# A change to a kernel

A Trainium2 kernel in Tile. Each change is traced through the code before it is run; then its result is given, and at the end why.

## The inputs

From the reference program:

~~~python
D_MODEL = 1024
BATCH = 1
SEQ = 4096
DEPTH = 1
N_META = 16
D_MIX = D_MODEL
HEAD_DIM = 64
D_FOX = D_MIX // 2
D_RWKV = D_MIX - D_FOX
H_FOX = D_FOX // HEAD_DIM
H_RWKV = D_RWKV // HEAD_DIM
RANK_W = 64
RANK_A = 64
Q_BLOCK = 128
NORM_EPS = 1e-6
GN_EPS = 64e-5
NEG_INF = -1e30
FOX_SIZES = (D_FOX, D_FOX, D_FOX, H_FOX, D_FOX)
RWKV_SIZES = (D_RWKV, D_RWKV, D_RWKV, RANK_W, RANK_A, D_RWKV)
D_FOX_IN = sum(FOX_SIZES)
D_RWKV_IN = sum(RWKV_SIZES)
D_IN = D_FOX_IN + D_RWKV_IN
D_SHIFT = 3 * D_RWKV + RANK_W + RANK_A
kernel_name = "hymba_fox_rwkv7_hybrid_block"
_drawn_inputs = setup_inputs
def setup_inputs(seed: int = 0) -> dict:
    key = jax.random.key(seed)
    ks = jax.random.split(key, 20)
    nrm = jax.random.normal
    x = nrm(ks[0], (BATCH, SEQ, D_MODEL), jnp.float32)
    meta = nrm(ks[1], (N_META, D_MODEL), jnp.float32)
    norm_w = 1.0 + 0.1 * nrm(ks[2], (DEPTH, D_MODEL), jnp.float32)
    w_in = nrm(ks[3], (DEPTH, D_MODEL, D_IN), jnp.float32) * D_MODEL ** -0.5
    b_f = jax.random.uniform(ks[4], (DEPTH, H_FOX), jnp.float32, 1.0, 5.0)
    mu_shift = jax.random.uniform(ks[5], (DEPTH, D_SHIFT), jnp.float32)
    w0 = jax.random.uniform(ks[6], (DEPTH, D_RWKV), jnp.float32, -7.0, -1.0)
    w_up = 0.5 * nrm(ks[7], (DEPTH, RANK_W, D_RWKV), jnp.float32) * RANK_W ** -0.5
    a0 = 0.5 * nrm(ks[8], (DEPTH, D_RWKV), jnp.float32)
    a_up = 0.5 * nrm(ks[9], (DEPTH, RANK_A, D_RWKV), jnp.float32) * RANK_A ** -0.5
    k_k = 0.85 + 0.05 * nrm(ks[10], (DEPTH, D_RWKV), jnp.float32)
    k_a = 1.0 + 0.05 * nrm(ks[11], (DEPTH, D_RWKV), jnp.float32)
    r_k = 0.1 * nrm(ks[12], (DEPTH, H_RWKV, HEAD_DIM), jnp.float32)
    gn_w = 1.0 + 0.1 * nrm(ks[13], (DEPTH, D_RWKV), jnp.float32)
    gn_b = 0.02 * nrm(ks[14], (DEPTH, D_RWKV), jnp.float32)
    w_out = nrm(ks[15], (DEPTH, D_MIX, D_MODEL), jnp.float32) * D_MIX ** -0.5
    final_norm_w = 1.0 + 0.1 * nrm(ks[16], (D_MODEL,), jnp.float32)
    return {"x": x, "meta": meta, "norm_w": norm_w, "w_in": w_in, "b_f": b_f,
            "mu_shift": mu_shift, "w0": w0, "w_up": w_up, "a0": a0, "a_up": a_up,
            "k_k": k_k, "k_a": k_a, "r_k": r_k, "gn_w": gn_w, "gn_b": gn_b,
            "w_out": w_out, "final_norm_w": final_norm_w}
def setup_inputs(seed=0):
    import zlib
    import numpy as np
    out = dict(_drawn_inputs(seed))
    spreads = {}
    factors = {'w_up': 7.347, 'gn_b': 7.808}
    for name, (base, spread) in spreads.items():
        noise = np.random.default_rng([zlib.crc32(name.encode()), seed]).standard_normal(out[name].shape)
        drawn = base * np.exp(spread * noise) if base else spread * noise
        out[name] = __import__('jax').numpy.asarray(drawn.astype(out[name].dtype))
    for name, factor in factors.items():
        out[name] = (out[name] * factor).astype(out[name].dtype)
    return out
~~~

## The kernel

This version passes the check below. Parts that the changes do not touch are left out, as marked.

~~~python
import math
from contextlib import ExitStack
import concourse.bass as bass
import concourse.tile as tile
from concourse import mybir
from concourse._compat import with_exitstack
F32 = mybir.dt.float32
F32R = mybir.dt.float32r
F16 = mybir.dt.float16
BF16 = mybir.dt.bfloat16
AF = mybir.ActivationFunctionType
ALU = mybir.AluOpType
PSUM = bass.MemoryType.PSUM
DRAM = bass.MemoryType.DRAM
P = 128
D = 1024
KT = D // P
N_META = 16
HD = 64
NB = 256
C = 32
KAPPA = math.exp(-0.5)
NORM_EPS = 1e-6
GN_EPS = 64e-5
D_FOX = 512
COL_Q, COL_K, COL_V, COL_FL, COL_ZF = 0, 512, 1024, 1536, 1544
COL_R = 2056
COL_ZR = COL_R + 3 * 512 + 128
NRG = 13
U_SCALE = 2.0 ** 10
W_SCALE = 2.0 ** 15
UNSCALE = 1.0 / (U_SCALE * W_SCALE)
QK_SCALE = 2.0 ** 10
PR = (300000, 290000, 295000, 100000)
DBG = False
P_SHIFT = 15 * math.log(2.0)
@with_exitstack
def hymba_kernel(ctx: ExitStack, tc, x, meta, norm_w, w_in, b_f, mu_shift, w0, w_up, a0, a_up,
                 k_k, k_a, r_k, gn_w, gn_b, w_out, final_norm_w, out, stop_after=None):
    nc = tc.nc
    SEQ = x.shape[0]
    T = SEQ + N_META
    NFULL = SEQ // NB
    NT = SEQ // P
    TP = SEQ + P
    V, A, G, PE, SP = nc.vector, nc.scalar, nc.gpsimd, nc.tensor, nc.sync
    def mm(o, l, r, start=True, stop=True):
        PE.matmul(o, lhsT=l, rhs=r, start=start, stop=stop)
    def bc(ap, shape):
        return ap.to_broadcast(shape)
    const = ctx.enter_context(tc.tile_pool(name="const", bufs=1))
    dram = ctx.enter_context(tc.tile_pool(name="dram", bufs=1, space=DRAM))
    NBLK = NFULL + 1
    u_d = [dram.tile([P, 2, KT, NB], F16, name=f"u_d{b}") for b in range(NBLK)]
    yr_d = dram.tile([4, P, TP], F32, name="yr_d")
    ident = const.tile([P, P], F32, name="ident")
    G.memset(ident, 1.0)
    G.affine_select(out=ident, in_=ident, pattern=[[-1, P]], compare_op=ALU.is_equal, fill=0.0,
                    base=0, channel_multiplier=1)
    tri = const.tile([P, P], F32, name="tri")
    G.memset(tri, 1.0)
    G.affine_select(out=tri, in_=tri, pattern=[[1, P]], compare_op=ALU.is_ge, fill=0.0,
                    base=0, channel_multiplier=-1)
    onesb = const.tile([P, 2], BF16, name="onesb")
    G.memset(onesb, 1.0)
    blk = const.tile([P, P], F32, name="blk")
# ... lines 67 to 69 left out
    epsv = const.tile([P, 2], F32, name="epsv")
    G.memset(epsv[:, 0:1], GN_EPS)
    G.memset(epsv[:, 1:2], P_SHIFT)
    half = const.tile([P, 2], F32, name="half")
    G.memset(half[:, 0:1], -0.5)
    G.memset(half[:, 1:2], 0.5)
    nw = const.tile([P, KT], F32, name="nw")
    SP.dma_start(nw, norm_w[0].rearrange("(k p) -> p k", p=P))
    def prep_weights(pools, ranges, WU, n_out, nb_out=None, width=P):
        wpool, wps, eng = pools
        off = 0
        pieces = []
        for (c0, ncol) in ranges:
            if pieces and sum(m for (_, m) in pieces[-1][1]) + ncol <= width:
                pieces[-1][1].append((c0, ncol))
            else:
                pieces.append((off, [(c0, ncol)]))
            off += ncol
        for (off, cols) in pieces:
            n = sum(m for (_, m) in cols)
            ng = -(-n // P)
            g0 = off // P
            wst = wpool.tile([P, KT, width], F32, tag="wst", name="wst")
            a = 0
            for (c0, m) in cols:
                SP.dma_start(wst[:, :, a:a + m], w_in[0, :, c0:c0 + m].rearrange("(k p) n -> p k n", p=P))
                a += m
            eng.tensor_tensor(out=wst[:, :, :n], in0=wst[:, :, :n],
                              in1=bc(nw.unsqueeze(2), [P, KT, n]), op=ALU.mult)
            sq = WU[:, 1, :, off:off + n].bitcast(BF16)
            A.activation(sq, wst[:, :, :n], AF.Square)
            pss = wps.tile([P, 2], F32, tag="in", name="pss")
            for g in range(ng):
                m = min(P, n - g * P)
                for kt in range(KT):
                    mm(pss[:m, g:g + 1], sq[:, kt, g * P:g * P + m], onesb[:, 0:1], kt == 0, kt == KT - 1)
            ss = wpool.tile([P, 2], F32, tag="ss", name="ss")
            sc = wpool.tile([P, 2], F32, tag="sc", name="sc")
            if n < ng * P:
                V.memset(ss, 1.0)
            for g in range(ng):
                m = min(P, n - g * P)
                V.tensor_scalar(out=ss[:m, g:g + 1], in0=pss[:m, g:g + 1], scalar1=1e-30, scalar2=None,
                                op0=ALU.add)
            no = n_out[:, g0:g0 + ng]
            G.tensor_tensor(out=sc[:, :ng], in0=ss[:, :ng], in1=bc(half[:, 0:1], [P, ng]), op=ALU.pow)
            G.tensor_tensor(out=no, in0=ss[:, :ng], in1=bc(half[:, 1:2], [P, ng]), op=ALU.pow)
            psb = wps.tile([P, 256], F32, tag="in", name="psb")
            for g in range(ng):
                m = min(P, n - g * P)
                mm(psb[:, g * P:g * P + m], bc(sc[:, g:g + 1], [P, P]), ident[:, :m])
            V.scalar_tensor_tensor(out=wst[:, :, :n], in0=wst[:, :, :n], scalar=W_SCALE,
                                   in1=bc(psb[:, :n].unsqueeze(1), [P, KT, n]),
                                   op0=ALU.mult, op1=ALU.mult)
            A.activation(WU[:, 0, :, off:off + n], wst[:, :, :n], AF.Copy)
            V.tensor_tensor(out=WU[:, 1, :, off:off + n], in0=wst[:, :, :n], in1=WU[:, 0, :, off:off + n],
                            op=ALU.subtract)
            if nb_out is not None:
                psn = wps.tile([P, 256], F32, tag="in", name="psn")
                for g in range(ng):
                    m = min(P, n - g * P)
                    mm(psn[:, g * P:g * P + m], bc(n_out[:, g0 + g:g0 + g + 1], [P, P]), ident[:, :m])
                V.tensor_copy(nb_out[:, off:off + n], psn[:, :n])
    blocks = [(b, b * NB, NB) for b in range(NFULL)] + [(NFULL, SEQ, N_META)]
    def h_rows(t0, n):
        res = []
        if t0 < N_META:
            k = min(n, N_META - t0)
            res.append((0, k, meta[t0:t0 + k, :]))
        a = max(t0, N_META)
        if a < t0 + n:
            res.append((a - t0, t0 + n - a, x[a - N_META:t0 + n - N_META, :]))
        return res
    NJ = NT + 1
    q_d = [dram.tile([2, P, TP], F16, name=f"q_d{p}") for p in range(4)]
    k_d = [dram.tile([2, P, TP], F16, name=f"k_d{p}") for p in range(4)]
    v_d = [dram.tile([2, TP, P], F16, name=f"v_d{p}") for p in range(4)]
    zf_d = [dram.tile([TP, P], F32, name=f"zf_d{p}") for p in range(4)]
    zr_d = dram.tile([4, P, TP], F32, name="zr_d")
    c_d = dram.tile([8, TP], F32, name="c_d")
    yf_d = dram.tile([SEQ, D_FOX], F32, name="yf_d")
    p_d = dram.tile([NRG, P, TP], F32, name="p_d")
    blk2h = const.tile([P, 2], F32, name="blk2h")
# ... lines 153 to 155 left out
    scs = const.tile([P, 4, 2, 2], F32, name="scs")
    with ExitStack() as rs:
        wr = rs.enter_context(tc.tile_pool(name="wr", bufs=1))
        wp = rs.enter_context(tc.tile_pool(name="wp", bufs=8))
        fi = rs.enter_context(tc.tile_pool(name="fi", bufs=2))
        prj = rs.enter_context(tc.tile_pool(name="prj", bufs=2))
        ps_in = rs.enter_context(tc.tile_pool(name="ps_in", bufs=2, space=PSUM))
        ps_mm = rs.enter_context(tc.tile_pool(name="ps_mm", bufs=2, space=PSUM))
        ps_sx = rs.enter_context(tc.tile_pool(name="ps_sx", bufs=1, space=PSUM))
        ps_chz = rs.enter_context(tc.tile_pool(name="ps_chz", bufs=1, space=PSUM))
        ps_ch = rs.enter_context(tc.tile_pool(name="ps_ch", bufs=1, space=PSUM))
        ps_y = rs.enter_context(tc.tile_pool(name="ps_y", bufs=1, space=PSUM))
        nR = wr.tile([P, 14], F32, name="nR")
        s1 = wr.tile([P, 14], F32, name="s1")
        s2 = wr.tile([P, 14], F32, name="s2")
        muT = wr.tile([P, NRG], F32, name="muT")
        SP.dma_start(muT, mu_shift[0].rearrange("(g p) -> p g", p=P))
        def pvec(ap, nm):
            t = wr.tile([P, 4], F32, name=nm)
            SP.dma_start(t, ap.rearrange("(g p) -> p g", p=P))
            return t
# ... lines 177 to 182 left out
        G.tensor_scalar(out=a0T, in0=a0T, scalar1=0.5, scalar2=None, op0=ALU.mult)
        ka1 = wr.tile([P, 4], F32, name="ka1")
        ka2 = wr.tile([P, 4], F32, name="ka2")
        G.tensor_scalar(out=ka1, in0=kaT, scalar1=0.5, scalar2=None, op0=ALU.mult)
        G.tensor_scalar(out=ka2, in0=kaT, scalar1=-0.5, scalar2=1.0, op0=ALU.mult, op1=ALU.add)
        wup = wr.tile([65, 512], F32, name="wup")
        SP.dma_start(wup[0:64, :], w_up[0])
        SP.dma_start(wup[64:65, :], w0)
        aup = wr.tile([P, 512], F32, name="aup")
        SP.dma_start(aup[64:128, :], a_up[0])
        j64 = wr.tile([P, P], F32, name="j64")
        G.tensor_scalar(out=j64, in0=blk, scalar1=1.0 / HD, scalar2=None, op0=ALU.mult)
        cm = wr.tile([P, P], F32, name="cm")
        G.tensor_tensor(out=cm, in0=ident, in1=j64, op=ALU.subtract)
        mtri = wr.tile([P, P], F32, name="mtri")
# ... lines 198 to 202 left out
        mask = wr.tile([P, 64], F32, name="mask")
# ... lines 204 to 212 left out
        xinit = wr.tile([P, 8, C], F32, name="xinit")
# ... lines 214 to 218 left out
        S = wr.tile([P, 4, HD], F32, name="S0")
        V.memset(S, 0.0)
        wunit = lambda: wp.tile([P, 2, KT, 256], F16, tag="w", name="wu")
        with ExitStack() as st0:
            xp = st0.enter_context(tc.tile_pool(name="xp", bufs=2))
            wprep = st0.enter_context(tc.tile_pool(name="wprep", bufs=2))
            def make_u(bi):
                b, t0, n = blocks[bi]
                u = xp.tile([P, 2, KT, NB], F16, tag="u", name="u")
                for s in range(-(-n // P)):
                    m = min(P, n - s * P)
                    xt = xp.tile([P, D], F32, tag="xt", name="xt", bufs=3)
# ... lines 231 to 234 left out
                    xs = xp.tile([P, 2, D], F16, tag="xs", name="xs")
                    ss = xp.tile([P, 1], F32, tag="xss", name="xss")
                    rst = xp.tile([P, 1], F32, tag="xrs", name="xrs")
# ... lines 238 to 249 left out
            make_u(0)
            wR = []
            for j in range(7):
                n = min(256, NRG * P - j * 256)
                wR.append(wunit())
                g = slice(2 * j, 2 * j + n // P)
                prep_weights((wprep, ps_in, G), [(COL_R + 256 * j, n)], wR[j], nR[:, g], width=256)
                V.tensor_scalar(out=nR[:, g], in0=nR[:, g], scalar1=UNSCALE, scalar2=None, op0=ALU.mult)
                V.tensor_tensor(out=s2[:, g], in0=nR[:, g], in1=muT[:, g], op=ALU.mult)
                V.tensor_tensor(out=s1[:, g], in0=nR[:, g], in1=s2[:, g], op=ALU.subtract)
                if j == 0:
                    make_u(1)
            for bi in range(2, NBLK):
                make_u(bi)
        big = rs.enter_context(tc.tile_pool(name="big", bufs=2))
        tmpp = rs.enter_context(tc.tile_pool(name="tmpp", bufs=1))
        if DBG: tc.print_pool_usage_by_space(bass.MemoryType.SB)
        def load_u(bi):
            b, t0, n = blocks[bi]
            if n < NB:
                return u_tail
            u = fi.tile([P, 2, KT, NB], F16, tag="u", name="fu")
            SP.dma_start(u, u_d[b])
            return u
        u_tail = wr.tile([P, 2, KT, C], F16, name="u_tail")
        SP.dma_start(u_tail, u_d[NFULL][:, :, :, :C])
        phases = [[0, 1]] + [[b] for b in range(2, NFULL - 2)] + [[NFULL - 2, NFULL - 1, NFULL]]
        cars = [None] * 7
        width = [NB if n == NB else C for (_, _, n) in blocks]
        def in_proj(bi, u, j):
            t0, n = blocks[bi][1], width[bi]
            m = 1 if j == 6 else 2
            g = slice(2 * j, 2 * j + m)
            ps = ps_in.tile([P, 2, NB], F32, tag="in", name="ps_in")
            prt = fi.tile([P, 2, NB], F32, tag="prt", name="prt")
            for i in range(m):
                k = 0
                for kt in range(KT):
                    for (w, h) in ((0, 0), (0, 1), (1, 0)):
                        mm(ps[:, i, :n], wR[j][:, w, kt, i * P:(i + 1) * P], u[:, h, kt, :n], k == 0, k == 23)
                        k += 1
                A.activation(prt[:, i, :n], ps[:, i, :n], AF.Copy, scale=s1[:, 2 * j + i:2 * j + i + 1])
                V.scalar_tensor_tensor(out=prt[:, i, 1:n], in0=ps[:, i, 0:n - 1],
                                       scalar=s2[:, 2 * j + i:2 * j + i + 1],
                                       in1=prt[:, i, 1:n], op0=ALU.mult, op1=ALU.add)
            if cars[j] is not None:
                V.tensor_tensor(out=prt[:, :m, 0], in0=prt[:, :m, 0], in1=cars[j][:, :m], op=ALU.add)
            if n == NB:
                cars[j] = prj.tile([P, 2], F32, tag=f"car{j}", name="car")
                V.tensor_tensor(out=cars[j][:, :m], in0=ps[:, :m, n - 1], in1=s2[:, g], op=ALU.mult)
            SP.dma_start(p_d[g, :, t0:t0 + n].rearrange("g p t -> p g t"), prt[:, :m, :n])
        WF = wr.tile([P, 2, KT, 8], F16, name="WF")
        nfl = wr.tile([P, 1], F32, name="nfl")
        nflb = wr.tile([P, 8], F32, name="nflb")
        lf = wr.tile([P, NJ, 8], F32, name="lf")
        bfb = wr.tile([P, 8], F32, name="bfb")
        SP.dma_start(bfb, bc(b_f, [P, 8]))
        wpools = (fi, ps_in, V)
        def pair_weights(p):
            wqk, wvz = wunit(), wunit()
            n = fi.tile([P, 4], F32, tag="n", name="fn")
            nb = fi.tile([P, 2 * P], F32, tag="nb", name="fnb", bufs=4)
            prep_weights(wpools, [(COL_Q + p * P, P), (COL_K + p * P, P)], wqk, n[:, 0:2])
            prep_weights(wpools, [(COL_V + p * P, P), (COL_ZF + p * P, P)], wvz, n[:, 2:4], nb)
            V.tensor_scalar(out=nb[:, 0:P], in0=nb[:, 0:P], scalar1=0.5 / QK_SCALE, scalar2=None, op0=ALU.mult)
            V.tensor_scalar(out=nb[:, P:], in0=nb[:, P:], scalar1=UNSCALE, scalar2=None, op0=ALU.mult)
            g = fi.tile([P, 1], F32, tag="g", name="fg")
            V.tensor_tensor(out=g, in0=n[:, 0:1], in1=n[:, 1:2], op=ALU.mult)
            V.tensor_scalar(out=g, in0=g, scalar1=HD ** -0.5, scalar2=None, op0=ALU.mult)
            psg = ps_in.tile([P, 4], F32, tag="in", name="psg")
            mm(psg[:, 0:1], blk, g)
            mm(psg[:, 1:3], bc(g, [P, P]), blk2h)
            gs = fi.tile([P, 4], F32, tag="gs", name="gs")
            V.tensor_scalar(out=gs[:, 0:3], in0=psg[:, 0:3], scalar1=1e-8, scalar2=None, op0=ALU.max)
            sq = fi.tile([P, 1], F32, tag="sqs", name="sqs", bufs=4)
            V.reciprocal(sq, gs[:, 0:1])
            V.tensor_tensor(out=sq, in0=sq, in1=g, op=ALU.mult)
            V.tensor_scalar(out=sq, in0=sq, scalar1=UNSCALE * QK_SCALE, scalar2=None, op0=ALU.mult)
            sc, isc = scs[:, p, 0], scs[:, p, 1]
            V.tensor_scalar(out=sc, in0=gs[:, 1:3], scalar1=QK_SCALE ** -2, scalar2=None, op0=ALU.mult)
            V.reciprocal(isc, sc)
            V.tensor_scalar(out=isc, in0=isc, scalar1=-1.0, scalar2=None, op0=ALU.mult)
            return dict(wqk=wqk, wvz=wvz, nb=nb, sq=sq)
        def qk_block(p, w, bi, u):
            b, t0, n = blocks[bi]
            wqk = w["wqk"]
            ps = ps_in.tile([P, 2, NB], F32, tag="in", name="ps_qk")
            qk = fi.tile([P, 2, 2, NB], F16, tag="qk", name="qk")
            for j in range(2):
                i = 0
                for kt in range(KT):
                    for (ww, h) in ((0, 0), (0, 1), (1, 0)):
                        mm(ps[:, j, :n], wqk[:, ww, kt, j * P:(j + 1) * P], u[:, h, kt, :n], i == 0, i == 23)
                        i += 1
                s = w["sq"] if j == 0 else UNSCALE * QK_SCALE
                A.activation(qk[:, j, 0, :n], ps[:, j, :n], AF.Copy, scale=s)
                V.scalar_tensor_tensor(out=qk[:, j, 1, :n], in0=ps[:, j, :n], scalar=s, in1=qk[:, j, 0, :n],
                                       op0=ALU.mult, op1=ALU.subtract)
                dst = (q_d, k_d)[j][p]
                SP.dma_start(dst[:, :, t0:t0 + n].rearrange("a p t -> p a t"), qk[:, j, :, :n])
        def vz_block(p, w, bi, u):
            b, t0, n = blocks[bi]
            wvz, nb = w["wvz"], w["nb"]
            ns = -(-n // P)
            m = min(n, P)
            ps = ps_in.tile([P, 2, 2 * P], F32, tag="in", name="ps_vz")
# ... lines 356 to 361 left out
            if p == 0:
                psf = ps_in.tile([P, 2, 8], F32, tag="in", name="psf")
# ... lines 364 to 371 left out
            vt = fi.tile([P, 2, 2, 2, HD], F16, tag="vt", name="vt")
# ... lines 373 to 385 left out
            V.scalar_tensor_tensor(out=zt[:m, :ns], in0=th[:m, :ns], scalar=1.0, in1=zt[:m, :ns],
                                   op0=ALU.add, op1=ALU.mult)
            V.tensor_tensor(out=zt[:m, :ns], in0=zt[:m, :ns], in1=bc(nb[:m, 0:P].unsqueeze(1), [m, ns, P]),
                            op=ALU.mult)
            SP.dma_start(zf_d[p][t0:t0 + n].rearrange("(s t) e -> t s e", t=m), zt[:m, :ns])
        def t1k(n=256):
            return fi.tile([P, max(256, NJ * 8)], F32, tag="t1k", name="t1k", bufs=5)[:, :n]
        zn = wr.tile([P, 4], F32, name="zn")
        def gate_weights():
            wz = [wunit(), wunit()]
            for j in range(2):
                prep_weights(wpools, [(COL_ZR + 256 * j, P), (COL_ZR + 256 * j + P, P)], wz[j],
                             zn[:, 2 * j:2 * j + 2])
            V.tensor_scalar(out=zn, in0=zn, scalar1=0.5 * UNSCALE, scalar2=None, op0=ALU.mult)
            return wz
        def gate_block(wz, j, bi, u):
            b, t0, n = blocks[bi]
            ps = ps_in.tile([P, 2, NB], F32, tag="in", name="ps_zr")
            zt = fi.tile([P, 2, NB], F32, tag="prt", name="zt2")
            th = fi.tile([P, 2, NB], F32, tag="prt", name="th2")
            for g in range(2):
                i = 0
                for kt in range(KT):
                    for (ww, h) in ((0, 0), (0, 1), (1, 0)):
                        mm(ps[:, g, :n], wz[j][:, ww, kt, g * P:(g + 1) * P], u[:, h, kt, :n], i == 0, i == 23)
                        i += 1
                A.activation(zt[:, g, :n], ps[:, g, :n], AF.Copy, scale=zn[:, 2 * j + g:2 * j + g + 1])
                A.activation(th[:, g, :n], ps[:, g, :n], AF.Tanh, scale=zn[:, 2 * j + g:2 * j + g + 1])
            V.scalar_tensor_tensor(out=zt[:, :, :n], in0=th[:, :, :n], scalar=1.0, in1=zt[:, :, :n],
                                   op0=ALU.add, op1=ALU.mult)
            SP.dma_start(zr_d[2 * j:2 * j + 2, :, t0:t0 + n].rearrange("g p t -> p g t"), zt[:, :, :n])
        def forget():
            N = NJ * 8
            xx, e, s, s2_, acc = (t1k(N) for _ in range(5))
            j8 = lambda t: t.rearrange("p (j h) -> p j h", h=8)
            V.tensor_tensor(out=j8(xx), in0=lf, in1=bc(bfb.unsqueeze(1), [P, NJ, 8]), op=ALU.add)
            V.scalar_tensor_tensor(out=e, in0=xx, scalar=-1.0, in1=xx, op0=ALU.mult, op1=ALU.max)
            A.activation(e, e, AF.Exp, scale=-1.0)
            V.tensor_scalar(out=s, in0=e, scalar1=2.0, scalar2=None, op0=ALU.add)
            V.reciprocal(s, s)
            V.tensor_tensor(out=s, in0=s, in1=e, op=ALU.mult)
            V.tensor_tensor(out=s2_, in0=s, in1=s, op=ALU.mult)
            V.tensor_scalar(out=acc, in0=s2_, scalar1=2.0 / 15, scalar2=2.0 / 13, op0=ALU.mult, op1=ALU.add)
            for dd in (11, 9, 7, 5, 3, 1):
                V.tensor_tensor(out=acc, in0=acc, in1=s2_, op=ALU.mult)
                V.tensor_scalar(out=acc, in0=acc, scalar1=2.0 / dd, scalar2=None, op0=ALU.add)
            V.tensor_tensor(out=acc, in0=acc, in1=s, op=ALU.mult)
            V.scalar_tensor_tensor(out=lf.rearrange("p j h -> p (j h)"), in0=xx, scalar=0.0, in1=acc,
                                   op0=ALU.min, op1=ALU.subtract)
            last = fi.tile([8, 2], F32, tag="rowl", name="rowl")
            V.memset(last, 0.0)
            for j0 in range(0, NJ, 4):
                k = min(4, NJ - j0)
                psc = ps_in.tile([8, 4, P], F32, tag="in", name="fpsc")
                for j in range(k):
                    mm(psc[:, j], lf[:, j0 + j], tri)
                row = fi.tile([8, 4 * P], F32, tag="row", name="row", bufs=1)
                for j in range(k):
                    V.tensor_scalar(out=row[:, j * P:(j + 1) * P], in0=psc[:, j],
                                    scalar1=last[:, 0:1] if j == 0 else row[:, j * P - 1:j * P],
                                    scalar2=None, op0=ALU.add)
                last = fi.tile([8, 2], F32, tag="rowl", name="rowl")
                V.tensor_copy(last[:, 0:1], row[:, k * P - 1:k * P])
                SP.dma_start(c_d[:, j0 * P:(j0 + k) * P], row[:, :k * P])
        for ph in phases:
            us = [load_u(bi) for bi in ph]
            for j in range(7):
                for bi, u in zip(ph, us):
                    in_proj(bi, u, j)
        V.memset(lf, 0.0)
        for ps_ in ((0, 1), (2, 3)):
            with tc.high_priority(offset=PR[3]):
                if ps_[0] == 0:
                    prep_weights(wpools, [(COL_FL, 8)], WF, nfl, nflb)
                    V.tensor_scalar(out=nflb, in0=nflb, scalar1=UNSCALE, scalar2=None, op0=ALU.mult)
                ws = [pair_weights(p) for p in ps_]
                if ps_[0] == 2:
                    wz = gate_weights()
            for ph in phases:
                us = [load_u(bi) for bi in ph]
                for p, w in zip(ps_, ws):
                    for f in (qk_block, vz_block):
                        for bi, u in zip(ph, us):
                            f(p, w, bi, u)
                if ps_[0] == 2:
                    for j in range(2):
                        for bi, u in zip(ph, us):
                            gate_block(wz, j, bi, u)
            if ps_[0] == 0:
                with tc.high_priority(offset=PR[3]):
                    forget()
        def rwkv_pre(pr, n, o, ns, t0):
# ... lines 478 to 480 left out
            Rr, Kk, Vv = pr[:, 0:4, sl], pr[:, 4:8, sl], pr[:, 8:12, sl]
            v4 = lambda ap: ap.rearrange("p g (c t) -> p g c t", t=C)
            v3 = lambda ap: ap.rearrange("p g (c t) -> p (g c) t", t=C)
            B4 = lambda t4: bc(t4.unsqueeze(2), [P, 4, ns])
            tw = tmpp.tile([65, P], F32, tag="tw", name="tw")
            V.memset(tw[64:65, :], 1.0)
            A.activation(tw[0:64, :ns], pr[0:64, 12, sl], AF.Tanh)
            psw = ps_mm.tile([P, 512], F32, tag="mm", name="psw")
            mm(psw[:ns], tw[:, :ns], wup)
            thw = tmpp.tile([P, 512], F32, tag="t1", name="thw")
            A.activation(thw[:ns], psw[:ns], AF.Tanh, scale=0.5)
            V.tensor_scalar(out=thw[:ns], in0=thw[:ns], scalar1=1.0, scalar2=None, op0=ALU.add)
            psc = ps_mm.tile([P, 4, P], F32, tag="mm", name="psc")
            for g in range(4):
                mm(psc[:, g, :ns], thw[:ns, g * P:(g + 1) * P], mtri[:ns, :ns])
            Pt = tmpp.tile([P, 4, 4, C + 1], F32, tag="Pt", name="Pt")
# ... lines 497 to 499 left out
            PC = big.tile([P, 4, nch], F32, tag="PC", name="PC")
            V.tensor_copy(PC, Pt[:, :, :, C])
            iP = tmpp.tile([P, 4, ns], F32, tag="iP", name="iP")
            A.activation(iP, psc[:, :, :ns], AF.Exp, scale=-1.0)
            psa = ps_mm.tile([P, 4, P], F32, tag="mm", name="psa")
            for g in range(4):
                mm(psa[:, g, :ns], aup[64:128, g * P:(g + 1) * P], pr[64:128, 12, sl])
            tha = tmpp.tile([P, 4, ns], F32, tag="tha", name="tha")
            for g in range(4):
                A.activation(tha[:, g], psa[:, g, :ns], AF.Tanh, scale=0.5, bias=a0T[:, g:g + 1])
            kk0 = tmpp.tile([P, 4, ns], F32, tag="kk0", name="kk0")
            V.tensor_tensor(out=kk0, in0=Kk, in1=B4(kkT), op=ALU.mult)
            t1 = tmpp.tile([P, 4, ns], F32, tag="t1", name="t1")
            A.activation(t1, kk0, AF.Square)
            pss = ps_mm.tile([P, 8], F32, tag="mm", name="psk")
            for g in range(4):
                mm(pss[:ns, 2 * g:2 * g + 2], t1[:, g], blk2h)
            rn2 = tmpp.tile([P, 8], F32, tag="rn2", name="rn2")
            V.tensor_scalar(out=rn2[:ns], in0=pss[:ns], scalar1=2.0, scalar2=2e-12, op0=ALU.mult, op1=ALU.add)
            V.reciprocal(rn2[:ns], rn2[:ns])
            psr = ps_mm.tile([P, 4, P], F32, tag="mm", name="psr")
# ... lines 521 to 526 left out
            AR = big.tile([P, 4, 4, 2, C], F32, tag="AR", name="AR")[:, :, :nch]
            BK = tmpp.tile([P, 4, 4, 2, C], F32, tag="BK", name="BK")[:, :, :nch]
# ... lines 529 to 539 left out
            psbo = ps_mm.tile([P, 4, P], F32, tag="mm", name="psbo")
            mm(psbo[:, :, :ns], blk, tha)
            bon = big.tile([P, 4, ns], F32, tag="bon", name="bon")
            V.tensor_tensor(out=bon, in0=psbo[:, :, :ns], in1=Vv, op=ALU.mult)
            SC = big.tile([P, 4, 4, 2 * C], F32, tag="SC", name="SC")
            AB = tmpp.tile([P, 4, 4, C], F32, tag="t1", name="AB")
            for c0 in range(0, nch, 2):
                w = min(2, nch - c0)
                psx = ps_sx.tile([P, 2, 4, 64], F32, tag="sx", name="psx")
# ... lines 549 to 565 left out
            BT = big.tile([P, 4, 4, 64], F32, tag="BT", name="BT")
            UV = big.tile([P, 4, 4, 64], F32, tag="UV", name="UV")
            prf = pr.rearrange("p g t -> p (g t)")
            for c0 in range(0, nch, 2):
                w = min(2, nch - c0)
                for which in range(2):
                    pst = ps_sx.tile([P, 2, 4, 64], F32, tag="sx", name="pst")
# ... lines 573 to 584 left out
            a_d = dram.tile([nh, C, C], F32, name="a_d", tag="a_d", bufs=3)
            x_d = dram.tile([nh, C, C], F32, name="x_d", tag="x_d", bufs=3)
# ... lines 587 to 589 left out
            Am = tmpp.tile([P, C * C], F32, tag="Am", name="Am")
# ... lines 591 to 594 left out
            X = tmpp.tile([P, 8, C], F32, tag="X", name="X", bufs=2)
            tm = tmpp.tile([P, 8, C], F32, tag="tm", name="tm")
# ... lines 597 to 604 left out
            XT = big.tile([P, 4, 4, C], F32, tag="XT", name="XT")
# ... lines 606 to 609 left out
        def chain_z(st, c):
            psz = ps_chz.tile([P, 4, HD], F32, tag="chz", name="psz")
            SC, UV, AR = st["SC"], st["UV"], st["AR"]
            for g in range(4):
                for hp in range(2):
                    q = slice(64 * hp, 64 * hp + 64)
                    z = slice(64 * hp, 64 * hp + 32)
                    mm(psz[z, g], SC[q, c, g, 0:C], UV[q, c, g], True, False)
                    mm(psz[z, g], AR[q, g, c, 0], S[q, g], False, True)
            return psz
        def chain_y(st, c, S0):
            SC, UV, AR, psy = st["SC"], st["UV"], st["AR"], st["psy"]
            for g in range(4):
                for hp in range(2):
                    q = slice(64 * hp, 64 * hp + 64)
                    yo = psy[q, g, c * C:(c + 1) * C]
                    mm(yo, S0[q, g], AR[q, g, c, 1], True, False)
                    mm(yo, UV[q, c, g], SC[q, c, g, C:2 * C], False, True)
        def rwkv_chain(st):
            nonlocal S
            XT, BT, UV, PC = st["XT"], st["BT"], st["UV"], st["PC"]
            st["psy"] = ps_y.tile([P, 4, P], F32, tag="y", name="psy")
            late = None
            for c in range(st["nch"]):
                spc = tmpp.tile([P, 4, HD], F32, tag="spc", name="spc")
                V.tensor_tensor(out=spc, in0=S, in1=bc(PC[:, :, c:c + 1], [P, 4, HD]), op=ALU.mult)
                psz = chain_z(st, c)
                Z = tmpp.tile([P, 4, HD], F32, tag="Z", name="Z", bufs=2)
# ... lines 638 to 641 left out
                psu = ps_ch.tile([P, 4, HD], F32, tag="ch", name="psu")
# ... lines 643 to 648 left out
                pso = ps_ch.tile([P, 4, HD], F32, tag="ch", name="pso")
# ... lines 650 to 653 left out
                Sn = tmpp.tile([P, 4, HD], F32, tag="S", name="S", bufs=3)
                V.tensor_tensor(out=Sn, in0=pso, in1=spc, op=ALU.add)
                late = (c, S)
                S = Sn
            chain_y(st, *late)
        def rwkv_post(st):
            ns, t0, psy, bon = st["ns"], st["t0"], st["psy"], st["bon"]
            Y = tmpp.tile([P, 4, ns], F32, tag="Y", name="Y")
            A.activation(Y, psy[:, :, :ns], AF.Copy)
            psd = ps_mm.tile([P, 4, P], F32, tag="mm", name="psd")
            mm(psd[:, :, :ns], cm, Y)
            sq = tmpp.tile([P, 4, ns], F32, tag="sqd", name="sqd")
            A.activation(sq, psd[:, :, :ns], AF.Square)
            psv = ps_mm.tile([P, 4, P], F32, tag="mm", name="psv")
# ... lines 668 to 679 left out
        def pre(k):
            t0, ns = subs[k]
            pr = prj.tile([P, NRG, P], F32, tag="pr", name="pr")
            if ns < P:
                V.memset(pr[:, 8:12, ns:ns + C], 0.0)
            SP.dma_start(pr[:, :, :ns], p_d[:, :, t0:t0 + ns].rearrange("g p t -> p g t"))
            return rwkv_pre(pr, P, 0, ns, t0)
        AHEAD = 2
        with tc.high_priority(offset=PR[1]):
# ... lines 689 to 698 left out
    if stop_after == "R":
        with tc.tile_pool(name="dbg", bufs=2) as dbg:
            for g in range(4):
                for i in range(0, T, 512):
                    w = min(512, T - i)
                    t = dbg.tile([P, 512], F32, name="dbgt")
# ... lines 705 to 707 left out
    with ExitStack() as fs:
        fw = fs.enter_context(tc.tile_pool(name="fw", bufs=1))
        at = fs.enter_context(tc.tile_pool(name="at", bufs=2))
        ps_q = fs.enter_context(tc.tile_pool(name="fps_q", bufs=3, space=PSUM))
        ps_o = fs.enter_context(tc.tile_pool(name="fps_o", bufs=2, space=PSUM))
        dmask = fw.tile([P, P], F32, name="dmask")
        G.memset(dmask, 0.0)
        G.affine_select(out=dmask, in_=dmask, pattern=[[-1, P]], compare_op=ALU.is_ge, fill=-1e38,
                        base=0, channel_multiplier=1)
        def attention(p, hp, at):
            h = 2 * p + hp
            q0 = 64 * hp
            Kt = at.tile([P, T], F16, tag="K", name="K")
            for a in range(2):
                SP.dma_start(Kt[64 * a:64 * a + 64, :], k_d[p][a, q0:q0 + 64, :T])
            Vt = at.tile([P, NJ, P], F16, tag="V", name="Vt")
            SP.dma_start(Vt[:, :NT], v_d[p][hp, :SEQ].rearrange("(j t) e -> t j e", t=P))
            SP.dma_start(Vt[:N_META, NT], v_d[p][hp, SEQ:T])
            cb = at.tile([P, T], F32, tag="cb", name="cb")
            SP.dma_start(cb, bc(c_d[h:h + 1, :T], [P, T]))
            V.tensor_scalar(out=cb, in0=cb, scalar1=scs[:, p, 1, hp:hp + 1], scalar2=None, op0=ALU.mult)
            for i in range(NT):
                if i % 4 == 0:
                    g = min(4, NT - i)
                    t0 = N_META + i * P
                    Q = at.tile([P, 2, 4 * P], F16, tag="Q", name="Q")
# ... lines 734 to 737 left out
                    Zt = at.tile([P, 4, HD], F32, tag="Z", name="Zt")
                    SP.dma_start(Zt[:, :g], zf_d[p][t0:t0 + g * P, q0:q0 + 64].rearrange("(s t) e -> t s e", t=P))
                W = N_META + P * (i + 1)
                qs = slice((i % 4) * P, (i % 4) * P + P)
                sp = at.tile([P, T], F32, tag="sp", name="sp")
                mt = at.tile([P, 16], F32, tag="mt", name="mt")
                cbm = at.tile([P, P], F32, tag="cbm", name="cbm")
                G.tensor_tensor(out=cbm, in0=cb[:, W - P:W], in1=dmask, op=ALU.add)
                ni = 0
                def ttr(ps, a, b, c1):
                    nonlocal ni
                    V.tensor_tensor_reduce(out=sp[:, a:b], in0=ps, in1=c1, scale=scs[:, p, 0, hp:hp + 1],
                                           scalar=(-3e38 if ni == 0 else mt[:, ni - 1:ni]),
                                           op0=ALU.add, op1=ALU.max, accum_out=mt[:, ni:ni + 1])
                    ni += 1
                for a in range(0, W, 1024):
                    b = min(a + 1024, W)
                    ps = ps_q.tile([P, 1024], F32, tag="q", name="ps_q")
# ... lines 756 to 764 left out
                nm = at.tile([P, 4], F32, tag="nm", name="nm")
# ... lines 766 to 769 left out
                pso = ps_o.tile([P, P], F32, tag="o", name="ps_o")
                for a in range(0, W, 2048):
# ... lines 772 to 774 left out
                    hl = at.tile([P, 2 * 2048], F16, tag="hl", name="hl")[:, :2 * nt * P]
# ... lines 776 to 780 left out
                    ht = at.tile([P, 32, P], F16, tag="ht", name="ht")[:, :2 * nt]
# ... lines 782 to 788 left out
                o1 = at.tile([P, HD], F32, tag="o1", name="o1")
# ... lines 790 to 796 left out
    if stop_after == "F":
        with tc.tile_pool(name="dbg", bufs=2) as dbg:
            for i in range(NT):
                t = dbg.tile([P, D_FOX], F32, name="dbgt")
# ... lines 801 to 803 left out
    with ExitStack() as os_:
        ow = os_.enter_context(tc.tile_pool(name="ow", bufs=1))
        op = os_.enter_context(tc.tile_pool(name="op", bufs=2))
        ps_t = os_.enter_context(tc.tile_pool(name="ops_t", bufs=2, space=PSUM))
        ps_p = os_.enter_context(tc.tile_pool(name="ops_p", bufs=2, space=PSUM))
        OH = ow.tile([P, KT, D], F32R, name="OH")
        OL = ow.tile([P, KT, D], F32R, name="OL")
        fnw = ow.tile([P, D], F32, name="fnw")
        SP.dma_start(fnw, bc(final_norm_w.unsqueeze(0), [P, D]))
        for kt in range(KT):
            wt = op.tile([P, D], F32, tag="wt", name="wt")
# ... lines 815 to 817 left out
        for i in range(NT):
            t0 = N_META + i * P
            yf = op.tile([P, D_FOX], F32, tag="yf", name="yf")
            SP.dma_start(yf, yf_d[i * P:(i + 1) * P])
            yr = op.tile([P, 4, P], F32, tag="yr", name="yr")
            zr = op.tile([P, 4, P], F32, tag="zr", name="zr")
            SP.dma_start(yr, yr_d[:, :, t0:t0 + P].rearrange("g p t -> p g t"))
            SP.dma_start(zr, zr_d[:, :, t0:t0 + P].rearrange("g p t -> p g t"))
            xt = op.tile([P, D], F32, tag="xt", name="oxt")
            SP.dma_start(xt, x[i * P:(i + 1) * P])
            yH = op.tile([P, KT, P], F32R, tag="yH", name="yH")
            yL = op.tile([P, KT, P], F32R, tag="yL", name="yL")
            pst = ps_t.tile([P, 4, P], F32, tag="t", name="ps_t")
# ... lines 831 to 837 left out
            psp = ps_p.tile([P, 2, 512], F32, tag="p", name="ps_p")
# ... lines 839 to 844 left out
            h = op.tile([P, D], F32, tag="h", name="h")
            V.tensor_tensor(out=h, in0=psp.rearrange("p c n -> p (c n)"), in1=xt, op=ALU.add)
            ss = op.tile([P, 2], F32, tag="ss", name="oss")
# ... lines 848 to 852 left out
_INS = ['x', 'meta', 'norm_w', 'w_in', 'b_f', 'mu_shift', 'w0', 'w_up', 'a0', 'a_up', 'k_k', 'k_a', 'r_k',
        'gn_w', 'gn_b', 'w_out', 'final_norm_w']
def kernel(**inputs):
# ... lines 856 to 862 left out
    for name in _INS:
# ... lines 864 to 867 left out
        args.append(nc.dram_tensor(f"in_{name}_dram", a.shape, _mybir.dt.from_np(a.dtype), kind="ExternalInput").ap())
    shape = arrays["in_x_dram"].shape
    args.append(nc.dram_tensor("out_0_dram", shape, _mybir.dt.from_np(_np.dtype("float32")), kind="ExternalOutput").ap())
# ... lines 871 to 875 left out
~~~

## The check

Each version is built for the chip and then run in the instruction-level simulator with its race detector on. The run must end, and the outputs must be finite and agree with the reference within bounds. A version can fail by a data race, a semaphore race, a deadlock, NaN or inf, wrong values, a read of memory that it has not written, or a refusal by the build. The simulator fills memory that was never written with NaN and refuses most reads of bytes that still belong to an earlier tile. Tile gives a tile its slot at its first write; tiles of one tag take their slots in the order in which the code first writes them, while other ready work may be reordered; a deadlock over slots is found when the kernel is built.

## Change 1, to the kernel above

~~~diff
--- before.py
+++ after.py
@@ -31,7 +31,8 @@
 W_SCALE = 2.0 ** 15
 UNSCALE = 1.0 / (U_SCALE * W_SCALE)
 QK_SCALE = 2.0 ** 10
-PR = (300000, 290000, 295000, 100000)
+PR = (300000, 290000, 295000)
+PREP = (9, 28, 0)
 DBG = False
 P_SHIFT = 15 * math.log(2.0)
 @with_exitstack
@@ -85,10 +86,8 @@
             else:
                 pieces.append((off, [(c0, ncol)]))
             off += ncol
-        for (off, cols) in pieces:
+        def load(off, cols):
             n = sum(m for (_, m) in cols)
-            ng = -(-n // P)
-            g0 = off // P
             wst = wpool.tile([P, KT, width], F32, tag="wst", name="wst")
             a = 0
             for (c0, m) in cols:
@@ -96,8 +95,15 @@
                 a += m
             eng.tensor_tensor(out=wst[:, :, :n], in0=wst[:, :, :n],
                               in1=bc(nw.unsqueeze(2), [P, KT, n]), op=ALU.mult)
+            A.activation(WU[:, 1, :, off:off + n].bitcast(BF16), wst[:, :, :n], AF.Square)
+            return wst
+        for (off, cols) in pieces:
+            wst = load(off, cols)
+            yield
+            n = sum(m for (_, m) in cols)
+            ng = -(-n // P)
+            g0 = off // P
             sq = WU[:, 1, :, off:off + n].bitcast(BF16)
-            A.activation(sq, wst[:, :, :n], AF.Square)
             pss = wps.tile([P, 2], F32, tag="in", name="pss")
             for g in range(ng):
                 m = min(P, n - g * P)
@@ -114,22 +120,22 @@
             no = n_out[:, g0:g0 + ng]
             G.tensor_tensor(out=sc[:, :ng], in0=ss[:, :ng], in1=bc(half[:, 0:1], [P, ng]), op=ALU.pow)
             G.tensor_tensor(out=no, in0=ss[:, :ng], in1=bc(half[:, 1:2], [P, ng]), op=ALU.pow)
-            psb = wps.tile([P, 256], F32, tag="in", name="psb")
+            yield
+            psb = wps.tile([P, 2, 256], F32, tag="in", name="psb")
             for g in range(ng):
                 m = min(P, n - g * P)
-                mm(psb[:, g * P:g * P + m], bc(sc[:, g:g + 1], [P, P]), ident[:, :m])
+                mm(psb[:, 0, g * P:g * P + m], bc(sc[:, g:g + 1], [P, P]), ident[:, :m])
+                if nb_out is not None:
+                    mm(psb[:, 1, g * P:g * P + m], bc(n_out[:, g0 + g:g0 + g + 1], [P, P]), ident[:, :m])
             V.scalar_tensor_tensor(out=wst[:, :, :n], in0=wst[:, :, :n], scalar=W_SCALE,
-                                   in1=bc(psb[:, :n].unsqueeze(1), [P, KT, n]),
+                                   in1=bc(psb[:, 0, :n].unsqueeze(1), [P, KT, n]),
                                    op0=ALU.mult, op1=ALU.mult)
+            if nb_out is not None:
+                V.tensor_copy(nb_out[:, off:off + n], psb[:, 1, :n])
             A.activation(WU[:, 0, :, off:off + n], wst[:, :, :n], AF.Copy)
             V.tensor_tensor(out=WU[:, 1, :, off:off + n], in0=wst[:, :, :n], in1=WU[:, 0, :, off:off + n],
                             op=ALU.subtract)
-            if nb_out is not None:
-                psn = wps.tile([P, 256], F32, tag="in", name="psn")
-                for g in range(ng):
-                    m = min(P, n - g * P)
-                    mm(psn[:, g * P:g * P + m], bc(n_out[:, g0 + g:g0 + g + 1], [P, P]), ident[:, :m])
-                V.tensor_copy(nb_out[:, off:off + n], psn[:, :n])
+            yield
     blocks = [(b, b * NB, NB) for b in range(NFULL)] + [(NFULL, SEQ, N_META)]
     def h_rows(t0, n):
         res = []
@@ -253,7 +259,8 @@
                 n = min(256, NRG * P - j * 256)
                 wR.append(wunit())
                 g = slice(2 * j, 2 * j + n // P)
-                prep_weights((wprep, ps_in, G), [(COL_R + 256 * j, n)], wR[j], nR[:, g], width=256)
+                for _ in prep_weights((wprep, ps_in, G), [(COL_R + 256 * j, n)], wR[j], nR[:, g], width=256):
+                    pass
                 V.tensor_scalar(out=nR[:, g], in0=nR[:, g], scalar1=UNSCALE, scalar2=None, op0=ALU.mult)
                 V.tensor_tensor(out=s2[:, g], in0=nR[:, g], in1=muT[:, g], op=ALU.mult)
                 V.tensor_tensor(out=s1[:, g], in0=nR[:, g], in1=s2[:, g], op=ALU.subtract)
@@ -288,6 +295,7 @@
                     for (w, h) in ((0, 0), (0, 1), (1, 0)):
                         mm(ps[:, i, :n], wR[j][:, w, kt, i * P:(i + 1) * P], u[:, h, kt, :n], k == 0, k == 23)
                         k += 1
+            for i in range(m):
                 A.activation(prt[:, i, :n], ps[:, i, :n], AF.Copy, scale=s1[:, 2 * j + i:2 * j + i + 1])
                 V.scalar_tensor_tensor(out=prt[:, i, 1:n], in0=ps[:, i, 0:n - 1],
                                        scalar=s2[:, 2 * j + i:2 * j + i + 1],
@@ -305,14 +313,9 @@
         bfb = wr.tile([P, 8], F32, name="bfb")
         SP.dma_start(bfb, bc(b_f, [P, 8]))
         wpools = (fi, ps_in, V)
-        def pair_weights(p):
-            wqk, wvz = wunit(), wunit()
-            n = fi.tile([P, 4], F32, tag="n", name="fn")
-            nb = fi.tile([P, 2 * P], F32, tag="nb", name="fnb", bufs=4)
-            prep_weights(wpools, [(COL_Q + p * P, P), (COL_K + p * P, P)], wqk, n[:, 0:2])
-            prep_weights(wpools, [(COL_V + p * P, P), (COL_ZF + p * P, P)], wvz, n[:, 2:4], nb)
-            V.tensor_scalar(out=nb[:, 0:P], in0=nb[:, 0:P], scalar1=0.5 / QK_SCALE, scalar2=None, op0=ALU.mult)
-            V.tensor_scalar(out=nb[:, P:], in0=nb[:, P:], scalar1=UNSCALE, scalar2=None, op0=ALU.mult)
+        def pair_weights(p, w):
+            wqk, n = wunit(), fi.tile([P, 4], F32, tag="n", name="fn")
+            yield from prep_weights(wpools, [(COL_Q + p * P, P), (COL_K + p * P, P)], wqk, n[:, 0:2])
             g = fi.tile([P, 1], F32, tag="g", name="fg")
             V.tensor_tensor(out=g, in0=n[:, 0:1], in1=n[:, 1:2], op=ALU.mult)
             V.tensor_scalar(out=g, in0=g, scalar1=HD ** -0.5, scalar2=None, op0=ALU.mult)
@@ -329,7 +332,14 @@
             V.tensor_scalar(out=sc, in0=gs[:, 1:3], scalar1=QK_SCALE ** -2, scalar2=None, op0=ALU.mult)
             V.reciprocal(isc, sc)
             V.tensor_scalar(out=isc, in0=isc, scalar1=-1.0, scalar2=None, op0=ALU.mult)
-            return dict(wqk=wqk, wvz=wvz, nb=nb, sq=sq)
+            w.update(wqk=wqk, sq=sq)
+            yield
+            wvz = wunit()
+            nb = fi.tile([P, 2 * P], F32, tag="nb", name="fnb", bufs=4)
+            yield from prep_weights(wpools, [(COL_V + p * P, P), (COL_ZF + p * P, P)], wvz, n[:, 2:4], nb)
+            V.tensor_scalar(out=nb[:, 0:P], in0=nb[:, 0:P], scalar1=0.5 / QK_SCALE, scalar2=None, op0=ALU.mult)
+            V.tensor_scalar(out=nb[:, P:], in0=nb[:, P:], scalar1=UNSCALE, scalar2=None, op0=ALU.mult)
+            w.update(wvz=wvz, nb=nb)
         def qk_block(p, w, bi, u):
             b, t0, n = blocks[bi]
             wqk = w["wqk"]
@@ -341,6 +351,7 @@
                     for (ww, h) in ((0, 0), (0, 1), (1, 0)):
                         mm(ps[:, j, :n], wqk[:, ww, kt, j * P:(j + 1) * P], u[:, h, kt, :n], i == 0, i == 23)
                         i += 1
+            for j in range(2):
                 s = w["sq"] if j == 0 else UNSCALE * QK_SCALE
                 A.activation(qk[:, j, 0, :n], ps[:, j, :n], AF.Copy, scale=s)
                 V.scalar_tensor_tensor(out=qk[:, j, 1, :n], in0=ps[:, j, :n], scalar=s, in1=qk[:, j, 0, :n],
@@ -391,14 +402,16 @@
         def t1k(n=256):
             return fi.tile([P, max(256, NJ * 8)], F32, tag="t1k", name="t1k", bufs=5)[:, :n]
         zn = wr.tile([P, 4], F32, name="zn")
-        def gate_weights():
-            wz = [wunit(), wunit()]
-            for j in range(2):
-                prep_weights(wpools, [(COL_ZR + 256 * j, P), (COL_ZR + 256 * j + P, P)], wz[j],
-                             zn[:, 2 * j:2 * j + 2])
-            V.tensor_scalar(out=zn, in0=zn, scalar1=0.5 * UNSCALE, scalar2=None, op0=ALU.mult)
-            return wz
-        def gate_block(wz, j, bi, u):
+        def gate_weights(j, w):
+            w["wz"] = wunit()
+            yield from prep_weights(wpools, [(COL_ZR + 256 * j, P), (COL_ZR + 256 * j + P, P)], w["wz"],
+                                    zn[:, 2 * j:2 * j + 2])
+            V.tensor_scalar(out=zn[:, 2 * j:2 * j + 2], in0=zn[:, 2 * j:2 * j + 2], scalar1=0.5 * UNSCALE,
+                            scalar2=None, op0=ALU.mult)
+        def forget_weights():
+            yield from prep_weights(wpools, [(COL_FL, 8)], WF, nfl, nflb)
+            V.tensor_scalar(out=nflb, in0=nflb, scalar1=UNSCALE, scalar2=None, op0=ALU.mult)
+        def gate_block(w, j, bi, u):
             b, t0, n = blocks[bi]
             ps = ps_in.tile([P, 2, NB], F32, tag="in", name="ps_zr")
             zt = fi.tile([P, 2, NB], F32, tag="prt", name="zt2")
@@ -407,8 +420,9 @@
                 i = 0
                 for kt in range(KT):
                     for (ww, h) in ((0, 0), (0, 1), (1, 0)):
-                        mm(ps[:, g, :n], wz[j][:, ww, kt, g * P:(g + 1) * P], u[:, h, kt, :n], i == 0, i == 23)
+                        mm(ps[:, g, :n], w["wz"][:, ww, kt, g * P:(g + 1) * P], u[:, h, kt, :n], i == 0, i == 23)
                         i += 1
+            for g in range(2):
                 A.activation(zt[:, g, :n], ps[:, g, :n], AF.Copy, scale=zn[:, 2 * j + g:2 * j + g + 1])
                 A.activation(th[:, g, :n], ps[:, g, :n], AF.Tanh, scale=zn[:, 2 * j + g:2 * j + g + 1])
             V.scalar_tensor_tensor(out=zt[:, :, :n], in0=th[:, :, :n], scalar=1.0, in1=zt[:, :, :n],
@@ -434,12 +448,12 @@
                                    op0=ALU.min, op1=ALU.subtract)
             last = fi.tile([8, 2], F32, tag="rowl", name="rowl")
             V.memset(last, 0.0)
-            for j0 in range(0, NJ, 4):
-                k = min(4, NJ - j0)
-                psc = ps_in.tile([8, 4, P], F32, tag="in", name="fpsc")
+            for j0 in range(0, NJ, 2):
+                k = min(2, NJ - j0)
+                psc = ps_in.tile([8, 2, P], F32, tag="in", name="fpsc")
                 for j in range(k):
                     mm(psc[:, j], lf[:, j0 + j], tri)
-                row = fi.tile([8, 4 * P], F32, tag="row", name="row", bufs=1)
+                row = fi.tile([8, 2 * P], F32, tag="row", name="row")
                 for j in range(k):
                     V.tensor_scalar(out=row[:, j * P:(j + 1) * P], in0=psc[:, j],
                                     scalar1=last[:, 0:1] if j == 0 else row[:, j * P - 1:j * P],
@@ -447,33 +461,33 @@
                 last = fi.tile([8, 2], F32, tag="rowl", name="rowl")
                 V.tensor_copy(last[:, 0:1], row[:, k * P - 1:k * P])
                 SP.dma_start(c_d[:, j0 * P:(j0 + k) * P], row[:, :k * P])
-        for ph in phases:
-            us = [load_u(bi) for bi in ph]
-            for j in range(7):
-                for bi, u in zip(ph, us):
-                    in_proj(bi, u, j)
+        wd = [{} for _ in range(6)]
+        unit = lambda f, *a: lambda bi, u: f(*a, bi, u)
+        passes = [
+            ([unit(lambda j, bi, u: in_proj(bi, u, j), j) for j in range(7)], []),
+            ([unit(f, p, wd[p]) for p in (0, 1) for f in (qk_block, vz_block)],
+             [forget_weights(), pair_weights(0, wd[0]), pair_weights(1, wd[1])]),
+            ([unit(f, p, wd[p]) for p in (2, 3) for f in (qk_block, vz_block)]
+             + [unit(gate_block, wd[4 + j], j) for j in range(2)],
+             [pair_weights(2, wd[2]), pair_weights(3, wd[3]), gate_weights(0, wd[4]), gate_weights(1, wd[5])])]
         V.memset(lf, 0.0)
-        for ps_ in ((0, 1), (2, 3)):
-            with tc.high_priority(offset=PR[3]):
-                if ps_[0] == 0:
-                    prep_weights(wpools, [(COL_FL, 8)], WF, nfl, nflb)
-                    V.tensor_scalar(out=nflb, in0=nflb, scalar1=UNSCALE, scalar2=None, op0=ALU.mult)
-                ws = [pair_weights(p) for p in ps_]
-                if ps_[0] == 2:
-                    wz = gate_weights()
-            for ph in phases:
+        chain_gens = lambda gens: (x for g in gens for x in g)
+        prep, n_ahead = iter(()), 0
+        for i, (units, _) in enumerate(passes):
+            for _ in prep:
+                pass
+            prep = chain_gens(passes[i + 1][1]) if i < 2 else iter(())
+            budget = PREP[i]
+            for ip, ph in enumerate(phases):
                 us = [load_u(bi) for bi in ph]
-                for p, w in zip(ps_, ws):
-                    for f in (qk_block, vz_block):
-                        for bi, u in zip(ph, us):
-                            f(p, w, bi, u)
-                if ps_[0] == 2:
-                    for j in range(2):
-                        for bi, u in zip(ph, us):
-                            gate_block(wz, j, bi, u)
-            if ps_[0] == 0:
-                with tc.high_priority(offset=PR[3]):
-                    forget()
+                for f in units:
+                    for bi, u in zip(ph, us):
+                        f(bi, u)
+                        if ip >= 4 and (budget > 0 or ip == len(phases) - 1):
+                            budget -= 1
+                            next(prep, None)
+            if i == 1:
+                forget()
         def rwkv_pre(pr, n, o, ns, t0):
             nch = ns // C
             nq = 4 * nch
~~~

### Trace

1. The hunks, in the diff's order.
 - Constants: `PR` loses its fourth entry, and `PREP = (9, 28, 0)` is new.
 - `prep_weights` becomes a generator. `load` holds the DMAs, the scaling and the Square into `WU[:, 1]`. Each piece has three yields: after the load, after the `pow` statistics, and at the end.
 - `psb` becomes [P, 2, 256] F32 in tag "in" and absorbs the former `psn`.
 - The wR loop drains its generator at once.
 - `in_proj`, `qk_block` and `gate_block` run all matmuls before any evacuation of `ps`.
 - `pair_weights(p, w)` becomes a generator. It fills a dict, and takes `wvz` and `nb` later.
 - `gate_weights(j, w)` and `forget_weights()` become generators.
 - `forget` steps by 2: `psc` is [8, 2, P], and `row` is [8, 256] with 2 buffers.
 - The driver becomes `passes`, which advances the next pass's weight work by `next(prep, None)` inside the current pass.

2. `psb`: 2 × 256 × 4 = 2048 bytes, exactly one bank. The matmuls into halves 0 and 1 are each start and stop. The Trainium skill's PSUM page says `first_mm` clears bits and not data, so a later start leaves the earlier results in place, and nothing accumulates across the halves. `scalar_tensor_tensor` has one PSUM input. `n_out` and `sc` are written by the `G` pow operations before these reads. This closes.

3. Evacuation after both groups: in `in_proj`, the 24 matmuls of i=0 finish before the start of i=1 in the same bank. Group 0 is complete, so the cleared bits cost nothing. `qk_block` and `gate_block` have the same form, with the same values read later.

4. `forget`: with NJ = 33, j0 runs 0, 2, ..., 32 and the last trip has k=1. `last` carries column `k * P - 1`, and `row` takes 2 × 1 KiB against the former 1 × 2 KiB. Values are unchanged. It is emitted after pass 1, when `lf` has been traced. `V.memset(lf, 0.0)` comes before pass 0, ahead of the `lf` writers in the p=0 `vz_block`, whose body is partly left out.

5. Names: are the dict entries present when read? `wd[0]` and `wd[1]` are filled by generators drained by `for _ in prep` at the start of pass 1 at the latest; `wd[2]` to `wd[5]` likewise before pass 2. `unit(f, p, wd[p])` calls `f(p, w, bi, u)`, and `gate_block(w, j, bi, u)` gets `wd[4 + j], j`. Signatures match. `zn` is scaled in per-j slices after its own pow.

6. Phases: NFULL is 16, so there are 1 + 12 + 1 = 14, with ip 0 to 13. The last is [14, 15, 16]; ip 1 to 12 hold one block each.

7. Slots of tag "w": `wp` has 8. Pass 0 starts with wR[0..6], so 7 are live. Steps of pass 0's prep: `forget_weights` takes 1–3 (WF is no "w" tile); `wqk` of pair 0 has two pieces (128 + 128 exceeds width 128), steps 4–9; step 10 is the `g` part; `wvz` begins at step 11. PREP[0] = 9 stops after `wqk` of pair 0, the eighth slot. Phase ip 4 spends 7 and ip 5 spends 2.

8. Is pass 0's last phase safe for the ninth tile? Step 10 follows (j=0, block 14) and step 11 follows (j=0, block 15). Step 11's Square into `wvz` needs wR[0]'s slot, and wR[0] is still to be read by (j=0, block 16). That unit's `ps` in tag "in" is written in the code before step 12's `pss`, so it does not queue behind the blocked work. wR[0] is then released and the Square can go. `wqk` of pair 1 loads at step 17, after (j=2, block 15), when wR[1] is done. `wvz` of pair 1 loads at step 24, after j=4 ends, when wR[2] is done. The 29 yields finish within steps 10–30. No cycle appears here.

9. Pass 1: does the same arithmetic hold for budget 28? Live "w" tiles are wqk0, wvz0, wqk1, wvz1. Four slots are free. Steps: pair 2 is 6 + 1 + 6 = 13, so 1–13; pair 3 takes 14–26. These fill wqk2, wvz2, wqk3, wvz3, and all 8 slots are taken. Step 27 resumes pair 3's tail, then enters `gate_weights(0, ...)`: `w["wz"] = wunit()` and its first load, whose Square is the first write of a ninth live tile. Step 28 runs the statistics part: `pss = wps.tile([P, 2], F32, tag="in", name="pss")` and its matmuls from `sq`.

10. Where do steps 27 and 28 fall? Pass 1 has 4 units per single-block phase, so 28 steps cover ip 4 to 10. Steps 27 and 28 follow the third and fourth units of ip 10. The earliest "w" tile that can free a slot is one of pairs 0 and 1, as pairs 2 and 3 are read only in pass 2. wqk0 is still read by `qk_block(0, ...)` at ip 11, 12 and 13, and wqk1 likewise.

11. Can the scheduler step around this? The Square may be passed over while other ready work runs, but tag order remains. `qk_block(0, ...)` at ip 11 writes `ps` in tag "in" after `pss` of step 28. So that `ps` waits for `pss` to be first written; `pss`'s matmul reads `sq`, waits for the Square, and the Square waits for a "w" slot; that slot waits for `qk_block`'s matmuls of ip 11 to 13, which write the waiting `ps`. The cycle is closed. Unlike step 8, there is a "in" tile of the blocked work ahead of the readers that must release the slot.

12. Does the unseen part of `vz_block` loosen it? wvz0 and wvz1 are also used by vz units at ip 11 to 13, whose printed `ps` is tag "in" as well. Every one of the four tiles that could free is read through a later "in" tile. The cycle stands on printed lines.

13. Remaining places: pass 2 has an empty prep iterator, so nothing is added there. `nb` and `sqs` have 4 buffers for 4 pairs; `n` is needed only inside its own pair's generator, so 2 suffice. SBUF totals do not grow noticeably.

14. Weighing: the arithmetic of the banks, names and pass 0 holds. The budget of 28 exceeds the 26 steps that the 8 slots allow by two, and step 28 puts a "in" tile behind an unobtainable "w" slot. This is certain under tag order and is found when the kernel is built. The forecast is a deadlock over slots.

Verdict before the run: it deadlocks (chance of passing: 5 in 100).

### Result

The version deadlocked.

~~~text
DeadlockException: Deadlock detected!
Tile wu_11240 (needed by I-11244, InstActivation from kernel.py::98) is waiting for a slot of tag 'w' of pool 'wp' (bufs=8); all of that tag's slots are held by wu_10203, wu_10730, wu_3044, wu_6431, wu_6829, wu_7292, wu_9110, wu_9691.
Tile wst_12323 (needed by I-12324, InstDMACopy from kernel.py::94) is waiting for a slot of tag 'wst' (without tag= or offset=, a tile's tag is its name) of pool 'fi' (bufs=2); all of that tag's slots are held by wst_11241, wst_12018.
Tile fu_11897 (needed by I-11898, InstDMACopy from kernel.py::279) is waiting for a slot of tag 'u' of pool 'fi' (bufs=2); all of that tag's slots are held by fu_11321, fu_11609.
If the tiles on a line above must be live at the same time, raise bufs= for their tag or give some of them another tag.
  line 885, in kernel: with _tile.TileContext(nc) as tc:
~~~

## Trying a fix

Steps 9 to 11 of the trace found this: wu_11240 is the first gate tile, I-11244 its Square, and the eight holders are the four pairs' tiles. The step-28 `pss` must follow block 16's `qk_block(0, ...)`. Step 14's limit of 26 misses that by one.

~~~diff
--- before.py
+++ after.py
@@ -33,5 +33,5 @@
 QK_SCALE = 2.0 ** 10
 PR = (300000, 290000, 295000)
-PREP = (9, 28, 0)
+PREP = (9, 25, 0)
 DBG = False
 P_SHIFT = 15 * math.log(2.0)
~~~

With 25, the last phase puts step 26 after block 14, the Square of step 27 after block 15 and the `pss` of step 28 after block 16 of `qk_block(0, ...)`. All readers of the first pair's `wqk` then precede it in tag "in". Step 33 comes after the last `vz_block(0, ...)`, so the second gate tile finds a slot. No buffer grows. The remaining risk is a value or race fault that the deadlock hid. Chance of passing: 89 in 100.

The patched version passed the check.

The run confirms that a budget of 25 removes the deadlock and that no value fault or race shows behind it; the patched version was not run on a chip. That 26 would be one too many was not run. The patch cures the fault for the check. Three steps move from ip 10 to the last phase, and step 38 and the last `zn` scaling now follow `forget()`. The printed code shows no other place to mend.

## Why change 1 failed

A tile that needs a slot still in use must be asked for so that every reader of the slot's holder comes ahead, in their shared tag, of any tile that depends on the new one. This follows from the stated order of first writes within a tag. In the first kernel `gate_weights()` stood after every reader of pairs 0 and 1.

On a chip. The build stops while the instructions are being ordered, so no program exists and nothing reaches a chip.

The trace in hindsight. Steps 9 to 11 decided it, and they hold. Step 8 asked the right question of pass 0; the same question for the last phase of pass 1 shows that the budget that fills the slots, the 26 of step 14, is not yet the safe one. A budget of 26 (not run) would put step 28 after block 15 of `qk_block(0, ...)`, ahead of the `ps` of block 16. The patched version grants 25, which puts it after block 16. Eight holders and a ninth waiter alone would also fit step 11 of pass 0, but the three `fu` numbers come after `wu_11240` and are 288 apart, which fits the phases from ip 11 of pass 1. Step 12 leans on the partly omitted `vz_block`, but only on its printed `ps`. The second and third message lines were not forecast; they likely follow from the same cycle.

To carry over. When weight preparation is interleaved into the pass before it, count the live tiles of the slot tag at each generator step. Then check that the last reader of the tile to be released is written in the code ahead of any tile, in a tag shared with that reader, that depends on the new one.
